# Four-layer transformer forward pass with several attention kinds and MLPs

A Trainium2 kernel in Tile, and a series of changes to it. Each change is traced through the code, then its result is given.

The kernel keeps 512 tokens as four blocks of 128 rows in `x` and computes each layer's projections with fp32 operands split into a rounded part `h` and a remainder `l`, which the Tensor engine multiplies into PSUM banks of the tags S, T, F and O. `to_xT` transposes a normalised token block into the `xT` pair, whose tiles come from the six `r16` slots of pool `big`; weight pairs come from the six `wh` and six `wl` slots of pool `prs`. `dense_a` accumulates all token blocks over the K blocks and evacuates one block after another, while `dense_b` is a generator that starts two units on columns 0 to 256, lets late transposes finish, and then does columns 256 to 512. Attention units are closures that `pipeline` issues with fixed lags, with `extras` and `fills` placed between them. Tile derives the semaphores and slot waits from the reads and writes in code order.

## The inputs

The reference program's inputs, by name, type and shape:

~~~text
x: float32 [1, 512, 1024]
mem: float32 [1, 256, 1024]
mix_norm: float32 [2, 1024]
a_w_in: float32 [1, 1024, 2560]
a_conv_w: float32 [1, 3, 768]
b_w_in: float32 [1, 1024, 1060]
b_q_gain: float32 [1, 64]
kv_norm: float32 [1024]
w_kv_shared: float32 [1024, 768]
k_gain: float32 [3, 64]
cmp_pos: float32 [2, 32, 64]
cmp_w1: float32 [2, 2048, 256]
cmp_w2: float32 [2, 256, 64]
rel_bias: float32 [32, 12]
mem_norm: float32 [1024]
mem_w_kv: float32 [2, 1024, 512]
mem_q_gain: float32 [2, 64]
mem_k_gain: float32 [2, 64]
w_out: float32 [2, 1024, 1024]
mlp_norm: float32 [2, 1024]
w_up: float32 [2, 1024, 4096]
w_down: float32 [2, 4096, 1024]
positions_2: int32 [1, 512]
ln_mix_g_2: float32 [2, 1024]
ln_mix_b_2: float32 [2, 1024]
mla_w_dq_2: float32 [1, 1024, 384]
mla_q_norm_2: float32 [1, 384]
mla_w_uq_2: float32 [1, 384, 1536]
mla_w_dkv_2: float32 [1, 1024, 320]
mla_kv_norm_2: float32 [1, 256]
mla_w_ukv_2: float32 [1, 256, 2048]
mla_w_o_2: float32 [1, 1024, 1024]
diff_w_qkv_2: float32 [1, 1024, 3072]
diff_lambda_q1_2: float32 [1, 64]
diff_lambda_k1_2: float32 [1, 64]
diff_lambda_q2_2: float32 [1, 64]
diff_lambda_k2_2: float32 [1, 64]
diff_subln_2: float32 [1, 128]
diff_w_o_2: float32 [1, 1024, 1024]
ln_ffn_g_2: float32 [2, 1024]
ln_ffn_b_2: float32 [2, 1024]
ffn_w_up_2: float32 [2, 1024, 4096]
ffn_w_down_2: float32 [2, 4096, 1024]
~~~

## The kernel

This version passes the check below. Parts that the changes do not touch are left out, as marked.

~~~python
import math
from contextlib import ExitStack
import numpy as np
import concourse.bass as bass
import concourse.tile as tile
from concourse import mybir
from concourse._compat import with_exitstack
FT = mybir.dt.float32
FR = mybir.dt.float32r
I32 = mybir.dt.int32
AF = mybir.ActivationFunctionType
OP = mybir.AluOpType
AX = mybir.AxisListType
PSUM = bass.MemoryType.PSUM
DRAM = bass.MemoryType.DRAM
P = 128
S = 512
D = 1024
NEG = -1e30
ALPHA = 4.0 ** 0.25
LAMBDA_INIT = 0.8 - 0.6 * math.exp(-0.3)
TWO_PI = 2.0 * math.pi
MAGIC = 12582912.0
NH = 12
MT = 4
@with_exitstack
def model_kernel(ctx: ExitStack, tc: tile.TileContext, I, out, tap=lambda *a: None, stop=0):
    nc = tc.nc
    cst = ctx.enter_context(tc.tile_pool(name="cst", bufs=1))
    strm = ctx.enter_context(tc.tile_pool(name="strm", bufs=3))
    prs = ctx.enter_context(tc.tile_pool(name="prs", bufs=6))
    big = ctx.enter_context(tc.tile_pool(name="big", bufs=6))
    wrk = ctx.enter_context(tc.tile_pool(name="wrk", bufs=5))
    sml = ctx.enter_context(tc.tile_pool(name="sml", bufs=22))
    psp = ctx.enter_context(tc.tile_pool(name="psp", bufs=3, space=PSUM))
    drm = ctx.enter_context(tc.tile_pool(name="drm", bufs=1, space=DRAM))
    def dram(src, off, dims):
        return bass.AP(tensor=src.tensor, offset=src.offset + off, ap=dims)
    def w4(name="w4"):
        return wrk.tile([P, 1024], FT, name=name, tag="w4")
    def small(w, name="st"):
        t = sml.tile([P, 12], FT, name=name, tag="st")
        return t[:, :w]
    def pair(name="pr"):
        h = prs.tile([P, 1024], FR, name=name + "h", tag="wh")
        l = prs.tile([P, 1024], FR, name=name + "l", tag="wl")
        return h, l
    rot = {"S": 0, "T": 0, "on": True}
    def bank(tag, name):
        return psp.tile([P, 512], FT, name=name, tag=tag, bufs=2)
# ... lines 51 to 54 left out
    def bankS(name="ps"):
        return turn("S", name)
    def bankT(name="pt"):
        return turn("T", name)
    def bankF(name="pf"):
        return bank("F", name)
    def bankB(name="po"):
        return bank("O", name)
    def bankST(name="pp"):
        return bankS(name + "s"), bankT(name + "t")
    def order(later, earlier):
        tc.add_manual_dep(
# ... lines 67 to 69 left out
    def mm(o, a, b, start, stop):
        return nc.tensor.matmul(o, a, b, start=start, stop=stop, skip_group_check=True)
    def split(h, l, src, scale=None):
        if scale is None:
            nc.scalar.activation(h, src, AF.Copy)
            nc.vector.tensor_sub(l, src, h.bitcast(FT))
        else:
            nc.scalar.activation(h, src, AF.Copy, scale=scale)
            nc.vector.scalar_tensor_tensor(l, src, scale, h.bitcast(FT), op0=OP.mult, op1=OP.subtract)
    ident = cst.tile([P, P], FT, name="ident")
# ... lines 80 to 82 left out
    mhalf = cst.tile([P, 16], FT, name="mhalf")
# ... lines 84 to 86 left out
    x = cst.tile([P, MT, D], FT, name="x")
    def r16(name, dtype=FR):
        return big.tile([P, 4096], dtype, name=name, tag="r16")
    def new_xT(name="xT"):
        return tuple(r16(name + c).rearrange("p (k n) -> p k n", k=8) for c in "hl")
    def bcast_row(src, off, n, name="gb"):
        t = wrk.tile([P, 1024], FT, name=name, tag="gb", bufs=2)
# ... lines 94 to 102 left out
    def wraw(segs):
        raw = strm.tile([P, 1024], FT, name="raw", tag="raw")
# ... lines 105 to 111 left out
    def wload(segs, ncols, gain=None):
# ... lines 113 to 119 left out
        return h, l
    def wcols(src, ld, k, c0, n, base=0):
        return wload([(0, (n,), dram(src, base + k * P * ld + c0, [[ld, P], [1, n]]))], n)
    def wblk(src, ld, k0, nk, c0, n, base=0):
        h, l = wload([(0, (nk, n), dram(src, base + k0 * P * ld + c0, [[ld, P], [P * ld, nk], [1, n]]))], nk * n)
        return (h[:, :nk * n].rearrange("p (k n) -> p k n", k=nk),
                l[:, :nk * n].rearrange("p (k n) -> p k n", k=nk))
    def wblk_segs(src, ld, k0, nk, c0, n, base=0):
        return [(0, (nk, n), dram(src, base + k0 * P * ld + c0, [[ld, P], [P * ld, nk], [1, n]]))]
    def dense_a(nK, lhs, weights, chunks, evac, tail=4, ntok=MT, late=None, ahead=3, hook=None):
        nch = len(chunks)
        dst = {}
        def alloc(t):
            if t in dst:
                return
            if nch == 2:
                if t == 0:
                    rot["S"] = rot["T"] = 0
                dst[t] = list(bankST("acc")) if t < 3 else [bankB("acc"), bankB("acc")]
            else:
                dst[t] = [bankT("acc") if t % 2 else bankS("acc")]
        W = {}
        def step(k, t, cs=range(nch)):
            alloc(t)
            wh, wl = W[k]
            lh, ll = lhs(k, t)
            for a, b, st, sp in ((lh, wh, k == 0, False), (lh, wl, False, False), (ll, wh, False, k == nK - 1)):
                for c in cs:
                    c0, c1 = chunks[c]
                    mm(dst[t][c][:, :c1 - c0], a, b[:, c0:c1], st, sp)
        head = max(0, nK - tail)
        k0 = 0
        if late is not None:
            k0 = min(ahead, nK)
            for k in range(k0):
                W[k] = weights(k)
            for t in range(ntok):
                if t == 2:
                    late()
                for k in range(k0):
                    step(k, t)
        for k in range(k0, head):
            W[k] = weights(k)
            for t in range(ntok):
                step(k, t)
        k0 = max(k0, head)
        for k in range(k0, nK):
            W[k] = weights(k)
        if hook:
            hook()
        for t in range(ntok):
            if nch == 2 and t == ntok - 1:
                for c in range(2):
                    for k in range(k0, nK):
                        step(k, t, (c,))
            else:
                for k in range(k0, nK):
                    step(k, t)
            evac(t, [dst[t][c][:, :c1 - c0] for c, (c0, c1) in enumerate(chunks)])
    def dense_b(xh, xl, nK, nU, weights, late, early, pre=None, early_late=None):
        def part_first(ps, its, a, b):
            firsts = []
            for p in range(3):
                for k in range(nK):
                    w, xx = its[k // 4][p // 2], (xh, xl, xh)[p]
                    for m in range(2):
                        i = mm(ps[m][:, a:b], w[:, k % 4, m * P:(m + 1) * P], xx[:, k, a:b],
                               p == 0 and k == 0, p == 2 and k == nK - 1)
                        if p == 0 and k == 0:
                            firsts.append(i)
            return firsts
        def part(ps, its, a, b, after):
            firsts = []
            for m in range(2):
                for k in range(nK):
                    wh, wl = its[k // 4]
                    ch = wh[:, k % 4, m * P:(m + 1) * P]
                    cl = wl[:, k % 4, m * P:(m + 1) * P]
                    i = mm(ps[m][:, a:b], ch, xh[:, k, a:b], k == 0 and a == 0, False)
                    if k == 0:
                        if after:
                            order(i, after[m])
                        firsts.append(i)
                    mm(ps[m][:, a:b], ch, xl[:, k, a:b], False, False)
                    mm(ps[m][:, a:b], cl, xh[:, k, a:b], False, k == nK - 1)
            return firsts
        W = dict(pre or {})
        def load(u):
            if u < nU and u not in W:
                W[u] = [weights(u, k0) for k0 in range(0, nK, 4)]
        st = []
        for u in range(2):
            load(u)
            if u == 1 and early_late:
                early_late()
            ps = bankST("pu")
            if pre and u in pre:
                st.append((ps, part_first(ps, W[u], 0, 256)))
            else:
                st.append((ps, part(ps, W[u], 0, 256, None)))
        late()
        for u, (ps, f) in enumerate(st):
            part(ps, W[u], 256, 512, f)
            if u == 1 and early:
                load(2)
            yield ps
        for u in range(2, nU):
            load(u)
            ps = bankST("pu")
            part(ps, W[u], 0, 512, None)
            if early:
                load(u + 1)
            yield ps
    def to_xT(xT, t, src, late=False):
        ts_ = slice(t * P, (t + 1) * P)
        for a, ps in enumerate((bankB("xt"), bankB("xt")) if late else bankST("xt")):
            for k in range(4):
                c0 = (4 * a + k) * P
                nc.tensor.transpose(ps[:, k * P:(k + 1) * P], src[:, c0:c0 + P], ident)
            ks_ = slice(4 * a, 4 * a + 4)
            split(xT[0][:, ks_, ts_], xT[1][:, ks_, ts_], ps.rearrange("p (k n) -> p k n", k=4))
    def rms_rstd(src, n=D, eps=1e-6):
# ... lines 242 to 245 left out
    def rms_norm(src, gb):
        r = rms_rstd(src)
        xn = w4("xn")
        if gb is None:
            nc.vector.tensor_scalar(xn, src, r, None, op0=OP.mult)
        else:
# ... lines 252 to 267 left out
    def layer_norm(t, ps, gb, bb, alpha=ALPHA, dst=None):
# ... lines 269 to 280 left out
        for c in (slice(0, 512), slice(512, D)) if dst is not None else (slice(0, D),):
            nc.vector.scalar_tensor_tensor(xt[:, c], xg[:, c], r, bb[:, c], op0=OP.mult, op1=OP.add)
            if dst is not None:
                nc.sync.dma_start(dst[:, c], xt[:, c])
    def head_norm(dst, src, nh, eps=1e-6, np_=P):
        sq = w4("hsq")[:np_]
        nc.scalar.activation(sq[:, :nh * 64], src, AF.Square)
        ss = small(nh, "hss")[:np_]
        nc.vector.reduce_sum(ss, sq[:, :nh * 64].rearrange("p (h d) -> p h d", d=64), axis=AX.X)
        r = rstd_of(ss, nh, 64, eps)
        nc.vector.tensor_tensor(dst.rearrange("p (h d) -> p h d", d=64),
                                src.rearrange("p (h d) -> p h d", d=64),
                                r[:, :, None].to_broadcast([np_, nh, 64]), op=OP.mult)
# ... lines 294 to 304 left out
    G = cst.tile([P, P], FT, name="G")
    def params():
        rows = cst.tile([P, P], FT, name="rows", tag="rows")
# ... lines 308 to 326 left out
    def gcol(key, i=0, p0=0, p1=P):
        return G[p0:p1, r0[key] + i:r0[key] + i + 1]
# ... lines 329 to 334 left out
                nc.scalar.activation(dst[0:64], src, AF.Copy, scale=g_in)
                nc.vector.scalar_tensor_tensor(dst[64:128], src, g_lo, dst[0:64].bitcast(FT),
                                               op0=OP.mult, op1=OP.subtract)
            else:
                nc.scalar.activation(dst[0:64], src, AF.Copy)
                nc.vector.tensor_sub(dst[64:128], src, dst[0:64].bitcast(FT))
    def pipeline(units, lags, extras=None, fills=None, started=0, post=None):
        extras, fills = extras or {}, fills or {}
        end = len(units) + max(lags)
        assert max(list(extras) + list(fills) + [0]) < end
        for s in range(min(list(extras) + [0]), end):
            for e in extras.get(s, ()):
                e()
            for i, lag in enumerate(lags):
                if (started if i == 0 else 0) <= s - lag < len(units):
                    units[s - lag][i]()
            for e in fills.get(s, ()):
                e()
            if post:
                post()
    def soft_half(half, scores, bias, scale):
        sp = [bankS("sp"), bankS("sp")]
        z = w4("z").rearrange("p (b n) -> p b n", b=2)
        mx, sm, rc = small(2, "mx"), small(2, "sm"), small(2, "rc")
        for b in range(2):
            i = 2 * half + b
# ... lines 361 to 371 left out
    def nkeys(i):
        return (i + 1) * P
# ... lines 374 to 376 left out
    def mask_of(i):
        return cmask[:, 384 - i * P:512]
# ... lines 379 to 382 left out
    def probs_T(half, z):
# ... lines 384 to 387 left out
        for a in range(half + 1):
            T = bankT("pT")
# ... lines 390 to 401 left out
        return tile_of
    def av(o, vs, pt, nkt, first=True, last=True):
        for kt in range(nkt):
            vh, vl = vs(kt)
            ph, pl = pt(kt)
            mm(o, vh, ph, first and kt == 0, False)
            mm(o, vh, pl, False, False)
            mm(o, vl, ph, False, last and kt == nkt - 1)
    def av_stack(o, vs, pt, nkt, first=True, last=True):
        for kt in range(nkt):
            ph, pl = pt(kt)
            mm(o, vs(kt), ph, first and kt == 0, False)
            mm(o, vs(kt), pl, False, last and kt == nkt - 1)
    def unstack(h, l, o, tmp):
        nc.scalar.activation(tmp, o[64:128], AF.Copy)
        nc.vector.tensor_add(tmp, o[0:64], tmp)
        nc.scalar.activation(h, tmp, AF.Copy)
        nc.gpsimd.tensor_tensor(l, tmp, h.bitcast(FT), op=OP.subtract)
# ... lines 420 to 425 left out
    def mem_kv(L, mT):
        ks, v = pair("mkv")
        ks = ks.rearrange("p (h n) -> p h n", h=4)
        v = v.rearrange("p (t h s d) -> p t h s d", t=2, h=4, s=2)
        its = {}
        def weights(k):
            if k % 2 == 0:
                its[k // 2] = wblk(I["mem_w_kv"], 512, k, 2, 0, 512, base=L * D * 512)
            h, l = its[k // 2]
            return h[:, k % 2, :], l[:, k % 2, :]
        kn = w4("kn").rearrange("p (t n) -> p t n", t=2)
        def evac(t, ps):
            head_norm(kn[:, t, :256], ps[0][:, :256], 4)
            split(v[:, t, :, 0, :], v[:, t, :, 1, :], ps[0][:, 256:].rearrange("p (h d) -> p h d", h=4))
        dense_a(8, lambda k, t: (mT[0][:, k, t * P:(t + 1) * P], mT[1][:, k, t * P:(t + 1) * P]),
                weights, [(0, 512)], evac, ntok=2)
        def finish():
            T = bankB("mkT").rearrange("p (a n) -> p a n", a=2)
            for t in range(2):
                for a in range(2):
                    nc.tensor.transpose(T[:, a, t * P:(t + 1) * P], kn[:, t, a * P:(a + 1) * P], ident)
            kv = ks.rearrange("p (a b) n -> p a b n", b=2)
            stack(kv[:, :, 0, :], kv[:, :, 1, :], T, f"mkg{L}")
            return ks, v
        return finish
    def mem_attention(L, qm, ks, v, oT):
        qs = []
        for a in range(2):
            T = bankB("mqT"), bankB("mqT")
            dup_T(T, dup_heads(qm[:, :, a * P:(a + 1) * P]))
            h, l = pair("mq")
            h, l = (v.rearrange("p (b n) -> p b n", b=2) for v in (h, l))
            for b in range(2):
                split(h[:, b, :], l[:, b, :], T[b], gcol(f"mqg{L}"))
            qs.append((h, l))
        units = []
        for i in range(0, MT, 2):
            for a in range(2):
                st = {}
                def first(i=i, a=a, st=st):
                    qh, ql = qs[a]
                    mx, sm, rc = small(4, "mmx"), small(4, "msm"), small(4, "mrc")
                    z = w4("mz").rearrange("p (a n) -> p a n", a=4)
                    for b in range(2):
                        sp = bankS("ms").rearrange("p (i n) -> p i n", i=2)
                        prev = None
                        for d in range(2):
                            qc = slice((i + d) * P, (i + d + 1) * P)
                            m1 = mm(sp[:, d, :], qh[:, b, qc], ks[:, 2 * a + b, :], d == 0, False)
                            if prev is not None:
                                order(m1, prev)
                            prev = mm(sp[:, d, :], ql[:, b, qc], ks[:, 2 * a + b, :], False, d == 1)
                        nc.vector.tensor_reduce(mx[:, 2 * b:2 * b + 2], sp, axis=AX.X, op=OP.max, negate=True)
                        for d in range(2):
                            c = 2 * b + d
                            nc.scalar.activation(z[:, c, :], sp[:, d, :], AF.Exp, bias=mx[:, c:c + 1],
                                                 accum_out=sm[:, c:c + 1])
                    nc.vector.reciprocal(rc, sm)
                    for d in range(4):
                        nc.gpsimd.tensor_scalar(z[:, d, :], z[:, d, :], rc[:, d:d + 1], 1.0, op0=OP.mult, op1=OP.mult)
                    st["z"] = z
                def second(i=i, a=a, st=st):
                    c0 = i * P
                    h, l = pair("mpt")
                    for b in range(2):
                        T = bankT("mT")
                        for kt in range(2):
                            for d in range(2):
                                o = kt * 256 + d * P
                                nc.tensor.transpose(T[:, o:o + P], st["z"][:, 2 * b + d, kt * P:(kt + 1) * P], ident)
                        split(h[:, b * 512:(b + 1) * 512], l[:, b * 512:(b + 1) * 512], T)
                    h, l = (v.rearrange("p (b k n) -> p b k n", b=2, k=2) for v in (h, l))
                    for b in range(2):
                        ob = bankB("mo")[:, :256]
                        av_stack(ob, lambda kt: v[:, kt, 2 * a + b].rearrange("p s d -> p (s d)"), lambda kt: (h[:, b, kt], l[:, b, kt]), 2)
                        p0 = slice(b * 64, b * 64 + 64)
                        unstack(oT[0][p0, 6 + a, c0:c0 + 256], oT[1][p0, 6 + a, c0:c0 + 256], ob, st["z"][p0, b, :])
                units.append((first, second))
        return units
    def xT_lhs(xT):
        return lambda k, t: (xT[0][:, k, t * P:(t + 1) * P], xT[1][:, k, t * P:(t + 1) * P])
    def wrounds(src, ld, c0, n, key=None):
        its = {}
        nk = 1024 // n
        def weights(k):
            b = k // nk
            if b not in its:
                m = min(nk, 8 - b * nk)
                its[b] = wload([(0, (m, n), dram(src, b * nk * P * ld + c0, [[ld, P], [P * ld, m], [1, n]]))], m * n,
# ... lines 515 to 517 left out
            return h[:, a:a + n], l[:, a:a + n]
        return weights
    def mem_q(xT, weights, hook=None):
        qm = w4("qm").rearrange("p (t n) -> p t n", t=MT)
        dense_a(8, xT_lhs(xT), weights, [(0, 256)], tail=8,
                evac=lambda t, ps: head_norm(qm[:, t, :], ps[0], 4), hook=hook)
        return qm
    C2 = [(0, 512), (512, 1024)]
    def w_out(src, base, oT, after, ks=range(8)):
        lhs = xT_lhs(oT)
        dense_a(len(ks), lambda k, t: lhs(ks[k], t), lambda k: wcols(src, D, ks[k], 0, D, base=base), C2, after)
    def w_out_part(src, base, oT, ks, alpha=None):
        lhs = xT_lhs(oT)
        todo = []
        W = {}
        def load(c, k):
            if c < 2 and (c, k) not in W:
                h, l = wblk(src, D, k, 2, c * 512, 512, base=base)
                for a in range(2):
                    W[c, k + a] = h[:, a, :], l[:, a, :]
        for c in range(2):
            for t in range(MT):
                def unit(c=c, t=t):
                    if t == 0:
                        for k in ks[::2]:
                            load(c, k)
                    if t == 2:
                        load(c + 1, ks[0])
                    ps = bankF("wo")
                    for k in ks:
                        (xh, xl), (wh, wl) = lhs(k, t), W[c, k]
                        mm(ps, xh, wh, k == ks[0], False)
                        mm(ps, xh, wl, False, False)
                        mm(ps, xl, wh, False, k == ks[-1])
                    xc = x[:, t, c * 512:(c + 1) * 512]
                    if alpha is None:
                        nc.vector.tensor_add(xc, xc, ps)
                    else:
                        nc.vector.scalar_tensor_tensor(xc, xc, alpha, ps, op0=OP.mult, op1=OP.add)
                todo.append(unit)
        return todo
    def seven(buf, k0, src, base, first, alpha):
        a11, a12, a21, a22 = (buf[:, 4 * k:4 * k + 4, 256 * t:256 * t + 256] for t, k in ((0, 0), (0, 1), (1, 0), (1, 1)))
        slots = [r16("rw", FT).rearrange("p (s k n) -> p s k n", s=4, k=2) for _ in range(2)]
# ... lines 562 to 565 left out
        def load(b, kh, nh):
            for i in range(2):
                nc.sync.dma_start(b[i], dram(src, base + (k0 + 4 * kh + 2 * i) * P * D + nh * 512,
                                             [[D, P], [P * D, 2], [1, 512]]))
# ... lines 570 to 619 left out
        def loads():
            load(b11, 0, 0)
            load(b12, 0, 1)
        return loads, [product("A", b11, a11, lambda: load(b22, 1, 1), True, 0, 0),
                       product("B", b11, "s", op5, True, 1, 1),
                       product("A", b11, "s", op6, False, 0, 1),
                       product("B", b22, "s", op3, False, 0, 1),
                       product("A", b12, "s3", op7, False, 1, 1),
                       product("B", b21, a12, None, True, 0, 0),
                       product("A", b21, a22, lambda: minus(b21, b21, b11), False, 1, 0)]
    def mlp(L, box, w_up, w_down, after, hook=None, tail=3, alpha=None):
        xT = box["xT"]
        wd = L * 4096 * D
        ups = dense_b(xT[0], xT[1], 8, 16,
                      lambda u, k0: wblk(w_up, 4096, k0, 4, u * 256, 256, base=L * D * 4096), lambda: None, True, early_late=box["late"])
        rot["on"] = False
        todo = []
        last = []
        r2 = None
        for u in range(16):
            if u % 4 == 0:
# ... lines 641 to 643 left out
                r2 = r16("r2", FT).rearrange("p (k n) -> p k n", k=8)
            ps = next(ups)
            rr = w4("rr").rearrange("p (a n) -> p a n", a=2)
            for m in range(2):
# ... lines 648 to 650 left out
            for _ in range(2 if u % 4 < 3 else 1):
                if todo:
                    operands, products, evacuation = todo.pop(0)
                    operands()
                    for e in last:
# ... lines 656 to 658 left out
        for e in last:
            e()
        rot["on"] = True
        rs = {}
        def lhs(k, t):
            if k not in rs:
                if hook:
                    h, l = pair("r")
                    h, l = (v.rearrange("p (a n) -> p a n", a=2) for v in (h, l))
                else:
                    if k == 0:
                        rs["t"] = new_xT("r")
                    h, l = (v[:, k:k + 2, :] for v in rs["t"])
                split(h, l, r2[:, k:k + 2, :])
                rs[k], rs[k + 1] = (h[:, 0], l[:, 0]), (h[:, 1], l[:, 1])
            return rs[k][0][:, t * P:(t + 1) * P], rs[k][1][:, t * P:(t + 1) * P]
        dense_a(8, lhs, lambda k: wcols(w_down, D, 24 + k, 0, D, base=wd), C2, after, tail=tail, hook=hook)
    rope_tab = {}
    def rotary():
# ... lines 678 to 699 left out
        tabs = cst.tile([P, 576], FT, name="tabs", tag="vk")
# ... lines 701 to 711 left out
    def rope(dst, src, t, nh, nf, key):
# ... lines 713 to 723 left out
        nc.vector.tensor_tensor(dst[:, :, :2 * nf], a, b, op=OP.add)
    def a_segs(u, k0):
        return wblk_segs(I["a_w_in"], 2560, k0, 4, (768, 1536, 0)[u % 3] + u // 3 * 256, 256)
    def halves(t):
# ... lines 728 to 737 left out
    cbias = cst.tile([P, NH * 56], FT, name="cbias", tag="bias").rearrange("p (h m) -> p h m", h=NH)
    gd = drm.tile([NH, 640], FT, name="gd")
# ... lines 740 to 792 left out
    for t in range(2, MT):
        rs0.append(rms_rstd(x[:, t, :]))
    nc.vector.tensor_sub(prw[2][1], raws[2], prw[2][0].bitcast(FT))
    norm_in(2, 1)
    split(*prw[3], wraw(a_segs(1, 4)))
    norm_in(3, 1)
    def tables():
        pc = bankB("cb")
        for m in range(31):
            o = 640 + 16 * (30 - m)
            nc.tensor.transpose(pc[:, m * NH:(m + 1) * NH], gs[:, o:o + P], ident[0:NH, 0:NH])
        nc.vector.tensor_copy(cbias[:, :, 0:31].rearrange("p h m -> p m h"),
                              pc[:, :31 * NH].rearrange("p (m h) -> p m h", h=NH))
    pre = {u: [halves(prw[2 * u + a]) for a in range(2)] for u in range(2)}
    oT = new_xT("oT")
    zu = dense_b(xT[0], xT[1], 8, 9,
                 lambda u, k0: wblk(I["a_w_in"], 2560, k0, 4, (768, 1536, 0)[u % 3] + u // 3 * 256, 256),
                 lambda: to_xT(xT, 3, xl[3], True), True, pre,
                 lambda: to_xT(xT, 2, xl[2]))
    m0 = {}
    def side(n):
        if n == 0:
            m0["m"] = mem_norms()
        if n == 1:
            mT = r16("mT").rearrange("p (s k n) -> p s k n", s=2, k=8)
            m0["T"] = mT[:, 0], mT[:, 1]
            for t in range(2):
                to_xT(m0["T"], t, m0["m"][t])
            m0["q"] = mem_q(xT, wrounds(I["a_w_in"], 2560, 2304, 256))
        if n == 2:
            m0["kv"] = mem_kv(0, m0["T"])
        if n == 3:
            m0["u"] = mem_attention(0, m0["q"], *m0["kv"](), oT)
            m0["u"][0][0]()
        if 4 <= n <= 6:
            m0["u"][n - 3][0]()
            m0["u"][n - 4][1]()
        if n == 6:
            m0["kv1"] = mem_kv(1, m0["T"])
        if n == 7:
            m0["u"][3][1]()
            m0["kv1"] = m0["kv1"]()
            tables()
    for j in range(3):
        pc = next(zu)
        if j == 0:
            params()
# ... lines 840 to 842 left out
        side(3 * j)
        pu = next(zu)
        for m in range(2):
            nc.vector.tensor_tensor(cs[:, m, :], pu[m], cs[:, m, :], op=OP.mult)
# ... lines 847 to 874 left out
    def load_cw():
        cw.extend(r16("cw" + c).rearrange("p (k n) -> p k n", n=256) for c in "hl")
        for k in range(0, 16, 4):
            raw = strm.tile([P, 1024], FT, name="raw", tag="raw").rearrange("p (k n) -> p k n", k=4)
# ... lines 879 to 889 left out
    vk = cst.tile([P, 576], FR, name="vk", tag="vk")
    kcs = kvn[:, 2048:2176].rearrange("p (s n) -> p s n", s=2)
    vcs = vk[:, :512].rearrange("p (g j s d) -> p g j s d", g=2, j=2, s=2)
    def evac_kv(c0, b):
        def evac(t, ps):
            if c0:
                nc.scalar.activation(kvt[:, t, 0:256], ps[0][:, :256], AF.Copy)
            head_norm(kvt[:, t, 256 + b * P:256 + (b + 1) * P], ps[0][:, c0:c0 + P], 2)
            split(vv[:, t, b, :, 0, :], vv[:, t, b, :, 1, :],
                  ps[0][:, c0 + P:c0 + 2 * P].rearrange("p (g d) -> p g d", g=2))
        return evac
# ... lines 901 to 905 left out
    def stack_keys(b):
        T = bankB("kT"), bankB("kT")
        dup_T(T, dup_heads(kvt[:, :, 256 + b * P:256 + (b + 1) * P]))
        for g in range(2):
            split(kd[:, b, g, 0, :], kd[:, b, g, 1, :], T[g], gcol(f"kg{b + 1}"))
    def compress(b):
# ... lines 912 to 952 left out
        T = bankB("hT")
# ... lines 954 to 956 left out
        if b == 0:
# ... lines 958 to 964 left out
            T = bankB("kcT")
# ... lines 966 to 988 left out
    extras = {}
    def at(step, fn):
        extras.setdefault(step, []).append(fn)
    nq = [kvn[:, 2176:3712], None]
    for n_, u in enumerate((4, 5, 0, 1, 2, 3)):
        g = u // 3
        pu = {}
        def prep1(u=u, g=g, pu=pu, n_=n_):
# ... lines 997 to 999 left out
            T = bankT("qT")
# ... lines 1001 to 1005 left out
            strip = wrk.tile([P, 2, S], FT, name="strip", tag="gb", bufs=2)
# ... lines 1007 to 1045 left out
        def prep3(u=u, pu=pu):
            z = pu["z"]
            T = bankT("cT")
# ... lines 1049 to 1057 left out
        for j in range(2):
            for half in range(2):
                pts = {}
                for b in range(2):
                    st = {}
                    def first(u=u, g=g, j=j, half=half, b=b, st=st, pu=pu):
                        def scores(o, i):
                            nn = o.shape[-1]
                            for s in range(2):
                                mm(o, pu["q"][:, j, i * P:(i + 1) * P], kd[:, b, g, s, :nn], s == 0, s == 1)
                        z, rc = soft_half(half, scores, lambda i: falling(pu["strip"][:, j, :nkeys(i)]), 1.0)
                        hcol = (2 * u + j) * 3 + 1 + b
                        scale_half(half, z, rc, [gates[:, 2 * half + a, hcol:hcol + 1] for a in range(2)])
                        st["z"] = z
                    def turned(half=half, st=st):
                        st["pt"] = probs_T(half, st["z"])
                    def second(u=u, g=g, j=j, half=half, b=b, st=st, pu=pu, pts=pts):
                        pt = st["pt"]
                        if b == 0:
                            pts["o"] = bankB("no")[:, :256]
                        ob = pts["o"]
                        av_stack(ob, lambda kt: vv[:, kt, b, g].rearrange("p s d -> p (s d)"), pt, 2 * half + 2,
                                 first=b == 0, last=False)
                        if b == 1:
                            c0 = half * 256
                            mm(ob, vcs[:, g, j].rearrange("p s d -> p (s d)"), pu["pc"][:, c0:c0 + 256], False, True)
                            p0 = slice(j * 64, j * 64 + 64)
                            unstack(*(o[p0, u, c0:c0 + 256].rearrange("p (t n) -> p t n", t=2) for o in oT),
                                    ob.rearrange("p (t n) -> p t n", t=2),
                                    qt[p0, 2 * half:2 * half + 2, u * P:(u + 1) * P])
                    units.append((first, turned, second))
    rnd = [wrounds(I["w_kv_shared"], 768, 0, 512, "kvn"), wrounds(I["w_kv_shared"], 768, 512, 256, "kvn"),
           wrounds(I["b_w_in"], 1060, 804, 256, "mixn"), wrounds(I["b_w_in"], 1060, 512, 292, "mixn"),
           *(wrounds(I["b_w_in"], 1060, c * 256, 256, "mixn") for c in range(2))]
    def rnd_pre(n, ks=(0, 2)):
        return lambda: [rnd[n](k) for k in ks]
    dense_a(8, xT_lhs(xT), rnd[0], [(0, 512)], evac_kv(256, 0), late=box2["late"], ahead=4, hook=rnd_pre(1))
    dense_a(8, xT_lhs(xT), rnd[1], [(0, 256)], evac_kv(0, 1), tail=8, hook=rnd_pre(2))
    next(c0_)
    next(c1_)
    qm = mem_q(xT, rnd[2], rnd_pre(3, (0, 3)))
    next(c0_)
    kd = r16("kd").rearrange("p (b g s n) -> p b g s n", b=2, g=2, s=2)
    qtv = r16("qt", FT)
    qt = qtv[:, :MT * 768].rearrange("p (t n) -> p t n", t=MT)
    gates = qtv[:, 3072:3216].rearrange("p (t n) -> p t n", t=MT)
    stack_keys(0)
    dense_a(8, xT_lhs(xT), rnd[3], [(0, 292)], evac_q2)
    next(c1_)
    for e in extras.pop(-5):
        e()
    next(c0_)
    rnd_pre(4, (0, 4))()
    next(c1_)
    next(c0_)
    next(c1_)
    units[0][0]()
    stack_keys(1)
    dense_a(8, xT_lhs(xT), rnd[4], [(0, 256)], lambda t, ps: head_norm(qt[:, t, 0:256], ps[0], 4))
    for e in extras.pop(-3):
        e()
    rnd_pre(5, (0, 4))()
    dense_a(8, xT_lhs(xT), rnd[5], [(0, 256)], lambda t, ps: head_norm(qt[:, t, 256:512], ps[0], 4))
    oT = new_xT("oT")
    tap("qt", qt)
    tap("gates", gates)
    tap("vcs", vcs.bitcast(FT))
    tap("cbias", cbias)
    mu = []
    at(1, lambda: mu.extend(mem_attention(1, qm, *m0["kv1"], oT)))
    for n in range(4):
        at(2 * n + 3, lambda n=n: mu[n][0]())
        at(3 * n + 5, lambda n=n: mu[n][1]())
    fills = {}
    for n, e in enumerate(w_out_part(I["w_out"], D * D, oT, (4, 5, 6, 7))):
        fills[18 + 4 * n] = [e]
    at(50, lambda: rot.update(on=False))
    pipeline(units, (0, 2, 3), extras, fills, 1)
    rot["on"] = True
    tap("oT1h", oT[0].bitcast(FT))
    tap("oT1l", oT[1].bitcast(FT))
    after, box = next_xT(res_norm(bcast_row(I["mlp_norm"], D, D)))
    w_out(I["w_out"], D * D, oT, after, range(4))
    tap("x2", x)
# ... lines 1142 to 1144 left out
    after, box2 = next_xT(norm)
    mlp(1, box, I["w_up"], I["w_down"], after)
    xT = box2["xT"]
    tap("x3", x)
# ... lines 1149 to 1151 left out
    def ln_rows(kind, L):
        return (bcast_row(I[f"ln_{kind}_g_2"], L * D, D), bcast_row(I[f"ln_{kind}_b_2"], L * D, D))
    def ln_next(rows_, alpha=ALPHA):
        def norm(t, ps):
            layer_norm(t, ps, *rows_, alpha)
            return x[:, t, :]
        return next_xT(norm)
    cmask = cst.tile([P, NH * 56], FT, name="cmask", tag="bias")[:, :512]
# ... lines 1160 to 1209 left out
        def evac(t, ps):
            rope(qr[:, t, :].rearrange("p (h d) -> p h d", d=64), ps[0].rearrange("p (h d) -> p h d", d=64),
                 t, 4, 32, "mla")
# ... lines 1213 to 1215 left out
    for hp in range(4):
# ... lines 1217 to 1227 left out
        def queries(hp=hp, gp=gp):
            T = bankT("qpT")
# ... lines 1230 to 1236 left out
        for hh in range(2):
# ... lines 1238 to 1255 left out
            for half in range(2):
                st = {}
                def first(hp=hp, hh=hh, half=half, st=st, ph=ph, gp=gp):
                    (qkh, qkl), qp = ph["qk"], gp["qp"]
                    def scores(o, i):
                        nn = o.shape[-1]
                        qs_ = slice(i * P, (i + 1) * P)
                        mm(o, qkh[:, qs_], qkh[:, 512:512 + nn], True, False)
                        mm(o, qkh[:, qs_], qkl[:, 512:512 + nn], False, False)
                        mm(o, qkl[:, qs_], qkh[:, 512:512 + nn], False, False)
                        mm(o, qp[:, hh, qs_], kps[:, 0, :nn], False, False)
                        mm(o, qp[:, hh, qs_], kps[:, 1, :nn], False, True)
                    z, rc = soft_half(half, scores, mask_of, 192.0 ** -0.5)
                    scale_half(half, z, rc)
                    st["z"] = z
                def turned(half=half, st=st):
                    st["pt"] = probs_T(half, st["z"])
                def second(h=h, hh=hh, half=half, st=st, gp=gp):
                    pt = st["pt"]
                    ob = bankB("lo")[:, :256]
                    v = gp["v"]
                    hc = slice(hh * P, (hh + 1) * P)
                    av(ob, lambda kt: (v[:, 0, kt, hc], v[:, 1, kt, hc]), pt, 2 * half + 2)
                    c0 = half * 256
                    split(oT[0][:, h, c0:c0 + 256], oT[1][:, h, c0:c0 + 256], ob)
# ... lines 1281 to 1305 left out
    nlam = cst.tile([P, 1], FT, name="nlam")
    nc.vector.tensor_tensor(nlam, lp[:, 1:2], lp[:, 0:1], op=OP.subtract)
    nc.vector.tensor_scalar(nlam, nlam, -LAMBDA_INIT, None, op0=OP.add)
    ones = cst.tile([P, P], FT, name="ones", tag="rows")
# ... lines 1310 to 1315 left out
    def diff_round(r, bank):
# ... lines 1317 to 1320 left out
        for part in range(3):
            for t in range(MT):
                def unit(part=part, t=t):
# ... lines 1324 to 1342 left out
                    if t == MT - 1:
                        rope_all(qk[:, part].rearrange("p t (h d) -> p t h d", d=64))
                todo.append(unit)
        return qk, v, todo
    def rope_all(v):
# ... lines 1348 to 1350 left out
        for c in range(2):
            nc.vector.tensor_tensor(w[:, 1, :, :, c * 8:(c + 1) * 8], v[:, :, :, (1 - c) * 8:(2 - c) * 8],
                                    ss[:, :, None, c * 8:(c + 1) * 8].to_broadcast([P, MT, 4, 8]), op=OP.mult)
        nc.vector.tensor_tensor(v[:, :, :, :16], w[:, 0], w[:, 1], op=OP.add)
    rot["on"] = False
    rounds = [diff_round(0, lambda t: (bankS, bankT, bankS, bankT)[t]("df"))]
    for n in (0, 1, 2, 4, 5, 6, 3, 7, 8, 9, 10, 11):
        if n == 3:
            box2["late"]()
        rounds[0][2][n]()
    oT = new_xT("oT")
    units = []
    extras = {}
    fills = {}
    for r in range(1, 4):
        def fill(r=r, n=0):
            if n == 0:
                rounds.append(diff_round(r, lambda t: bankF("df")))
            for e in rounds[r][2][3 * n:3 * n + 3]:
                e()
        for n in range(4):
            fills[4 * (r - 1) + n] = [lambda r=r, n=n: fill(r, n)]
    for n, e in enumerate(w_out_part(I["diff_w_o_2"], 0, oT, range(4), ALPHA)):
        fills.setdefault(10 + n, []).append(e)
    pend = []
    for h in range(8):
        ph = {}
        def head(h=h, ph=ph):
            qk, ph["v"], _ = rounds[h // 2]
            hc = slice(h % 2 * P, (h % 2 + 1) * P)
            T = bankST("dqT")
# ... lines 1382 to 1385 left out
            T = bankB("dkT")
            for t in range(MT):
                nc.tensor.transpose(T[:, t * P:(t + 1) * P], qk[:, 1, t, hc], ident)
            k2 = wrk.tile([P, 2, S], FR, name="dk", tag="gb", bufs=2)
            stack(k2[:, 0, :], k2[:, 1, :], T, None)
            ph["q"], ph["k"] = (qh, ql), k2
        for half in range(2):
            st = {}
            def first(h=h, half=half, st=st, ph=ph):
                (qh, ql), k2 = ph["q"], ph["k"]
                zs = []
                for s in range(2):
                    def scores(o, i):
                        nn = o.shape[-1]
                        mm(o, qh[:, s, i * P:(i + 1) * P], k2[:, s, :nn], True, False)
                        mm(o, ql[:, s, i * P:(i + 1) * P], k2[:, s, :nn], False, True)
                    zs.append(soft_half(half, scores, mask_of, 0.125))
                (z1, r1), (z2, r2) = zs
                scale_half(half, z2, r2, (nlam, nlam))
                for b in range(2):
                    nq = (2 * half + b + 1) * P
                    nc.vector.scalar_tensor_tensor(z1[:, b, :nq], z1[:, b, :nq], r1[:, b:b + 1], z2[:, b, :nq],
                                                   op0=OP.mult, op1=OP.add)
                st["z"] = z1
            def turned(half=half, st=st):
                st["pt"] = probs_T(half, st["z"])
            def second(h=h, half=half, st=st, ph=ph):
                pt = st["pt"]
                ob = bankB("do")
                v = ph["v"]
                hc = slice(h % 2 * P, (h % 2 + 1) * P)
                av(ob[:, :256], lambda kt: (v[:, 0, kt, hc], v[:, 1, kt, hc]), pt, 2 * half + 2)
                w = w4("dn").rearrange("p (a n) -> p a n", a=4)
                nc.scalar.activation(w[:, 0, :], ob[:, :256], AF.Square)
                for b in range(2):
                    mm(ob[:, 256 + b:257 + b], w[:, 0, b * P:(b + 1) * P], ones[:, 0:1], True, True)
                r = rstd_of(ob[:, 256:258], 2, P, 1e-6)
                def third():
                    for b in range(2):
                        nc.tensor.transpose(ob[:, 256 + b * P:256 + (b + 1) * P], r[:, b:b + 1].to_broadcast([P, P]), ident)
                    nc.scalar.activation(w[:, 2, :], ob[:, 256:], AF.Copy)
                    nc.vector.tensor_tensor(w[:, 3, :], ob[:, :256], w[:, 2, :], op=OP.mult)
                    c0 = half * 256
                    split(oT[0][:, h, c0:c0 + 256], oT[1][:, h, c0:c0 + 256], w[:, 3, :], gcol("sub"))
                pend.append(third)
            units.append((first, turned, second))
        at(2 * h - 1, head)
    def finish(keep=1):
        while len(pend) > keep:
            pend.pop(0)()
    pipeline(units, (0, 1, 2), extras, fills, post=finish)
    finish(0)
    rot["on"] = True
    tap("oT3h", oT[0].bitcast(FT))
    after, box = ln_next(ln_rows("mix", 1), 1.0)
    w_out(I["diff_w_o_2"], 0, oT, after, range(4, 8))
    tap("x6", x)
    rows_ = ln_rows("ffn", 1)
    def after(t, ps):
        layer_norm(t, ps, *rows_, alpha=1.0, dst=out[0, t * P:(t + 1) * P, :])
    mlp(1, box, I["ffn_w_up_2"], I["ffn_w_down_2"], after, tail=4, alpha=ALPHA)
def bucket_onehots():
    def bucket(d):
# ... lines 1449 to 1462 left out
_INS = ['x', 'mem', 'mix_norm', 'a_w_in', 'a_conv_w', 'b_w_in', 'b_q_gain', 'kv_norm', 'w_kv_shared', 'k_gain',
# ... lines 1464 to 1468 left out
def kernel(**inputs):
# ... lines 1470 to 1476 left out
    for name, a in data.items():
        arrays[f"in_{name}_dram"] = a
        I[name] = nc.dram_tensor(f"in_{name}_dram", a.shape, mybir.dt.from_np(a.dtype), kind="ExternalInput").ap()
    out = nc.dram_tensor("out_0_dram", (1, S, D), FT, kind="ExternalOutput").ap()
# ... lines 1481 to 1485 left out
~~~

## The check

Each version is built for the chip and then run in the instruction-level simulator with its race detector on. The run must end, and the outputs must be finite and agree with the reference within bounds. A version can fail by a data race (a PSUM bank conflict among them), a semaphore race, a deadlock, NaN or inf, wrong values, a read of memory that it has not written, or a refusal by the build. The simulator fills memory that was never written with NaN and refuses most reads of bytes that still belong to an earlier tile. Tile gives a tile its slot at its first write; tiles of one tag take their slots in the order in which the code first writes them, while other ready work may be reordered; a deadlock over slots is found when the kernel is built.

## Change 1, to the kernel above

~~~diff
--- before.py
+++ after.py
@@ -211,7 +211,7 @@
         for u in range(2):
             load(u)
             if u == 1 and early_late:
-                early_late()
+                late()
             ps = bankST("pu")
             if pre and u in pre:
                 st.append((ps, part_first(ps, W[u], 0, 256)))
~~~

The change makes `dense_b` call `late()` instead of `early_late()` before its second unit, keeping the later call to `late()`. Two things are to be checked: whether every token block of `xT` is written before `part` reads columns 256 to 512 for the `zu` call, and whether `box["late"]` still runs before `mlp` reads the columns it fills.

`xT` has four token blocks of 128 columns. For `zu`, `late` is `lambda: to_xT(xT, 3, xl[3], True)` and `early_late` is `lambda: to_xT(xT, 2, xl[2])`. With the edit `early_late` is only tested; the call at `u == 1` and the call after the loop both run `late`. Columns 384 to 511 are written twice with the same values. No other printed line transposes `xl[2]` into `xT`, so columns 256 to 383 receive no write.

After the loop, `part(ps, W[u], 256, 512, f)` issues `i = mm(ps[m][:, a:b], ch, xh[:, k, a:b], k == 0 and a == 0, False)`. For unit 0 and `k == 0` this reads 256 columns of `xT[0]`, of which 128 were never written. The read is refused there.

`mlp` passes `lambda: None` as `late` and `box["late"]` as `early_late`. Both calls now run the empty lambda, so no printed line runs `box["late"]` and `mlp` would read columns nobody filled. That is a second fault of the same kind; the first `next(zu)` comes earlier in the program, so the unwritten block of its `xT` is met first.

Verdict: it reads memory that it has not written, or goes out of bounds.

Result: the version read memory that it had not written, or went out of bounds.

~~~text
RuntimeError: Attempt to read data for sbuf tensor xTh_113 (id: 24) accessed memory that's partially uninitialized
~~~

## Change 2, to the kernel above

~~~diff
--- before.py
+++ after.py
@@ -176,7 +176,7 @@
                 for k in range(k0, nK):
                     step(k, t)
             evac(t, [dst[t][c][:, :c1 - c0] for c, (c0, c1) in enumerate(chunks)])
-    def dense_b(xh, xl, nK, nU, weights, late, early, pre=None, early_late=None):
+    def dense_b(xh, xl, nK, nU, weights, late, early, pre=None):
         def part_first(ps, its, a, b):
             firsts = []
             for p in range(3):
@@ -210,8 +210,6 @@
         st = []
         for u in range(2):
             load(u)
-            if u == 1 and early_late:
-                early_late()
             ps = bankST("pu")
             if pre and u in pre:
                 st.append((ps, part_first(ps, W[u], 0, 256)))
@@ -338,7 +336,7 @@
             else:
                 nc.scalar.activation(dst[0:64], src, AF.Copy)
                 nc.vector.tensor_sub(dst[64:128], src, dst[0:64].bitcast(FT))
-    def pipeline(units, lags, extras=None, fills=None, started=0, post=None):
+    def pipeline(units, lags, extras=None, fills=None, started=0):
         extras, fills = extras or {}, fills or {}
         end = len(units) + max(lags)
         assert max(list(extras) + list(fills) + [0]) < end
@@ -350,8 +348,6 @@
                     units[s - lag][i]()
             for e in fills.get(s, ()):
                 e()
-            if post:
-                post()
     def soft_half(half, scores, bias, scale):
         sp = [bankS("sp"), bankS("sp")]
         z = w4("z").rearrange("p (b n) -> p b n", b=2)
@@ -500,7 +496,7 @@
                         av_stack(ob, lambda kt: v[:, kt, 2 * a + b].rearrange("p s d -> p (s d)"), lambda kt: (h[:, b, kt], l[:, b, kt]), 2)
                         p0 = slice(b * 64, b * 64 + 64)
                         unstack(oT[0][p0, 6 + a, c0:c0 + 256], oT[1][p0, 6 + a, c0:c0 + 256], ob, st["z"][p0, b, :])
-                units.append((first, second))
+                units.append((lambda first=first: first(0), lambda first=first: first(1), second))
         return units
     def xT_lhs(xT):
         return lambda k, t: (xT[0][:, k, t * P:(t + 1) * P], xT[1][:, k, t * P:(t + 1) * P])
@@ -631,7 +627,7 @@
         xT = box["xT"]
         wd = L * 4096 * D
         ups = dense_b(xT[0], xT[1], 8, 16,
-                      lambda u, k0: wblk(w_up, 4096, k0, 4, u * 256, 256, base=L * D * 4096), lambda: None, True, early_late=box["late"])
+                      lambda u, k0: wblk(w_up, 4096, k0, 4, u * 256, 256, base=L * D * 4096), box["late"], True)
         rot["on"] = False
         todo = []
         last = []
@@ -662,13 +658,8 @@
         rs = {}
         def lhs(k, t):
             if k not in rs:
-                if hook:
-                    h, l = pair("r")
-                    h, l = (v.rearrange("p (a n) -> p a n", a=2) for v in (h, l))
-                else:
-                    if k == 0:
-                        rs["t"] = new_xT("r")
-                    h, l = (v[:, k:k + 2, :] for v in rs["t"])
+                h, l = pair("r")
+                h, l = (v.rearrange("p (a n) -> p a n", a=2) for v in (h, l))
                 split(h, l, r2[:, k:k + 2, :])
                 rs[k], rs[k + 1] = (h[:, 0], l[:, 0]), (h[:, 1], l[:, 1])
             return rs[k][0][:, t * P:(t + 1) * P], rs[k][1][:, t * P:(t + 1) * P]
@@ -807,8 +798,7 @@
     oT = new_xT("oT")
     zu = dense_b(xT[0], xT[1], 8, 9,
                  lambda u, k0: wblk(I["a_w_in"], 2560, k0, 4, (768, 1536, 0)[u % 3] + u // 3 * 256, 256),
-                 lambda: to_xT(xT, 3, xl[3], True), True, pre,
-                 lambda: to_xT(xT, 2, xl[2]))
+                 lambda: [to_xT(xT, t, xl[t], True) for t in (2, 3)], True, pre)
     m0 = {}
     def side(n):
         if n == 0:
@@ -824,13 +814,15 @@
         if n == 3:
             m0["u"] = mem_attention(0, m0["q"], *m0["kv"](), oT)
             m0["u"][0][0]()
+            m0["u"][0][1]()
         if 4 <= n <= 6:
             m0["u"][n - 3][0]()
-            m0["u"][n - 4][1]()
+            m0["u"][n - 3][1]()
+            m0["u"][n - 4][2]()
         if n == 6:
             m0["kv1"] = mem_kv(1, m0["T"])
         if n == 7:
-            m0["u"][3][1]()
+            m0["u"][3][2]()
             m0["kv1"] = m0["kv1"]()
             tables()
     for j in range(3):
@@ -1126,11 +1118,12 @@
     mu = []
     at(1, lambda: mu.extend(mem_attention(1, qm, *m0["kv1"], oT)))
     for n in range(4):
-        at(2 * n + 3, lambda n=n: mu[n][0]())
-        at(3 * n + 5, lambda n=n: mu[n][1]())
+        for b in range(2):
+            at(4 * n + 2 * b + 3, lambda n=n, b=b: mu[n][b]())
+        at(4 * n + 7, lambda n=n: mu[n][2]())
     fills = {}
     for n, e in enumerate(w_out_part(I["w_out"], D * D, oT, (4, 5, 6, 7))):
-        fills[18 + 4 * n] = [e]
+        fills[21 + 3 * n] = [e]
     at(50, lambda: rot.update(on=False))
     pipeline(units, (0, 2, 3), extras, fills, 1)
     rot["on"] = True
@@ -1354,10 +1347,10 @@
         nc.vector.tensor_tensor(v[:, :, :, :16], w[:, 0], w[:, 1], op=OP.add)
     rot["on"] = False
     rounds = [diff_round(0, lambda t: (bankS, bankT, bankS, bankT)[t]("df"))]
-    for n in (0, 1, 2, 4, 5, 6, 3, 7, 8, 9, 10, 11):
+    for n, e in enumerate(rounds[0][2]):
         if n == 3:
             box2["late"]()
-        rounds[0][2][n]()
+        e()
     oT = new_xT("oT")
     units = []
     extras = {}
@@ -1415,6 +1408,8 @@
                 v = ph["v"]
                 hc = slice(h % 2 * P, (h % 2 + 1) * P)
                 av(ob[:, :256], lambda kt: (v[:, 0, kt, hc], v[:, 1, kt, hc]), pt, 2 * half + 2)
+                while pend:
+                    pend.pop()()
                 w = w4("dn").rearrange("p (a n) -> p a n", a=4)
                 nc.scalar.activation(w[:, 0, :], ob[:, :256], AF.Square)
                 for b in range(2):
@@ -1430,11 +1425,8 @@
                 pend.append(third)
             units.append((first, turned, second))
         at(2 * h - 1, head)
-    def finish(keep=1):
-        while len(pend) > keep:
-            pend.pop(0)()
-    pipeline(units, (0, 1, 2), extras, fills, post=finish)
-    finish(0)
+    pipeline(units, (0, 1, 2), extras, fills)
+    pend.pop()()
     rot["on"] = True
     tap("oT3h", oT[0].bitcast(FT))
     after, box = ln_next(ln_rows("mix", 1), 1.0)
~~~

The change removes the early and post hooks of `dense_b` and `pipeline`, reissues `mem_attention` units in three steps, takes `r` from `pair`, and runs pending `third` calls inside `second`. Two things are to be checked: whether `first(0)` and `first(1)` together compute the scores of the unit's own query rows into `st["z"]`, and whether every `third` runs before its `oT` block is read.

In `mem_attention` the function is declared `def first(i=i, a=a, st=st)`, and `i` is 0 or 2, the unit's first query block. The units now hold `lambda first=first: first(0)` and `lambda first=first: first(1)`. The positional argument replaces `i`. `first(0)` scores query columns 0 to 255, and `first(1)`, through `qc = slice((i + d) * P, (i + d + 1) * P)`, scores columns 128 to 383. Each call computes all four `(b, d)` parts and ends with `st["z"] = z`, so the second call's tile replaces the first's.

`second` keeps its own `i`, with `c0 = i * P`. A unit with `i` = 0 therefore stores attention of queries 128 to 383 into `oT` columns 0 to 255, and a unit with `i` = 2 stores the same queries into columns 256 to 511. Everything read is written, so the numbers are finite but belong to other tokens.

For the `third` calls, unit 7's runs inside unit 8's `second` at step 10, ahead of that step's fill, and the final `pend.pop()()` precedes `w_out`. That place holds; the memory attention output is wrong.

Verdict: it gives wrong values.

Result: the version gave wrong values.

~~~text
output 0 (1, 512, 1024): relative error 1.113e+00 (under 2e-2 is asked for); farthest at (0, 0, 89): 4.110424995422363 for -2.1312830448150635
~~~

## Change 3, to the kernel above

~~~diff
--- before.py
+++ after.py
@@ -662,13 +662,8 @@
         rs = {}
         def lhs(k, t):
             if k not in rs:
-                if hook:
-                    h, l = pair("r")
-                    h, l = (v.rearrange("p (a n) -> p a n", a=2) for v in (h, l))
-                else:
-                    if k == 0:
-                        rs["t"] = new_xT("r")
-                    h, l = (v[:, k:k + 2, :] for v in rs["t"])
+                h, l = pair("r")
+                h, l = (v.rearrange("p (a n) -> p a n", a=2) for v in (h, l))
                 split(h, l, r2[:, k:k + 2, :])
                 rs[k], rs[k + 1] = (h[:, 0], l[:, 0]), (h[:, 1], l[:, 1])
             return rs[k][0][:, t * P:(t + 1) * P], rs[k][1][:, t * P:(t + 1) * P]
~~~

The change makes `lhs` in `mlp` always take its `r` tiles from `pair`, instead of from `new_xT` when there is no `hook`. Two things are to be checked: whether the six `wh` and six `wl` slots hold the tail's `wcols` weights and `r` pairs together at `tail=4`, and whether each `r` pair keeps its slot until the last token block has read it.

With `tail=4` and `nK` = 8, `head` is 4. `dense_a` takes `W[0]` to `W[3]` one by one, and `lhs` adds an `r` pair at `k` = 0 and `k` = 2: six pairs. The loop `for k in range(k0, nK)` then takes `W[4]` to `W[7]`, and `step(4, 0)` and `step(6, 0)` create the `r` pairs for blocks 4, 5 and 6, 7. That is again four plus two, six pairs in six `wh` and six `wl` slots. The earlier six are read only by steps with `k` below 4, and those need no tail tile, so their slots come free without a circle. With the default `tail=3`, three weights and two `r` pairs make five.

A pair has 1024 columns, viewed as two blocks of 512, which matches `r2[:, k:k + 2, :]`. `rs` keeps both blocks, and the last reads are those of token block 3 in `for c in range(2)`. Tile releases a tile only after all its accessors. Both tail `r` pairs are first written during token block 0, before the first `evac`, and `lhs` requests no further pair afterwards. Each pair keeps its bytes until its last matmul.

Verdict: it passes the check.

Result: the version passed the check.

## Change 4, to the kernel above

~~~diff
--- before.py
+++ after.py
@@ -176,7 +176,7 @@
                 for k in range(k0, nK):
                     step(k, t)
             evac(t, [dst[t][c][:, :c1 - c0] for c, (c0, c1) in enumerate(chunks)])
-    def dense_b(xh, xl, nK, nU, weights, late, early, pre=None, early_late=None):
+    def dense_b(xh, xl, nK, nU, weights, late, early, pre=None, early_late=False):
         def part_first(ps, its, a, b):
             firsts = []
             for p in range(3):
@@ -210,14 +210,13 @@
         st = []
         for u in range(2):
             load(u)
-            if u == 1 and early_late:
-                early_late()
             ps = bankST("pu")
             if pre and u in pre:
                 st.append((ps, part_first(ps, W[u], 0, 256)))
             else:
                 st.append((ps, part(ps, W[u], 0, 256, None)))
-        late()
+        if not early_late:
+            late()
         for u, (ps, f) in enumerate(st):
             part(ps, W[u], 256, 512, f)
             if u == 1 and early:
@@ -631,7 +630,7 @@
         xT = box["xT"]
         wd = L * 4096 * D
         ups = dense_b(xT[0], xT[1], 8, 16,
-                      lambda u, k0: wblk(w_up, 4096, k0, 4, u * 256, 256, base=L * D * 4096), lambda: None, True, early_late=box["late"])
+                      lambda u, k0: wblk(w_up, 4096, k0, 4, u * 256, 256, base=L * D * 4096), box["late"], True, early_late=True)
         rot["on"] = False
         todo = []
         last = []
@@ -807,8 +806,7 @@
     oT = new_xT("oT")
     zu = dense_b(xT[0], xT[1], 8, 9,
                  lambda u, k0: wblk(I["a_w_in"], 2560, k0, 4, (768, 1536, 0)[u % 3] + u // 3 * 256, 256),
-                 lambda: to_xT(xT, 3, xl[3], True), True, pre,
-                 lambda: to_xT(xT, 2, xl[2]))
+                 lambda: [to_xT(xT, t, xl[t], True) for t in (2, 3)], True, pre)
     m0 = {}
     def side(n):
         if n == 0:
@@ -1093,9 +1091,9 @@
         return lambda: [rnd[n](k) for k in ks]
     dense_a(8, xT_lhs(xT), rnd[0], [(0, 512)], evac_kv(256, 0), late=box2["late"], ahead=4, hook=rnd_pre(1))
     dense_a(8, xT_lhs(xT), rnd[1], [(0, 256)], evac_kv(0, 1), tail=8, hook=rnd_pre(2))
+    qm = mem_q(xT, rnd[2], rnd_pre(3, (0, 3)))
     next(c0_)
     next(c1_)
-    qm = mem_q(xT, rnd[2], rnd_pre(3, (0, 3)))
     next(c0_)
     kd = r16("kd").rearrange("p (b g s n) -> p b g s n", b=2, g=2, s=2)
     qtv = r16("qt", FT)
@@ -1103,21 +1101,21 @@
     gates = qtv[:, 3072:3216].rearrange("p (t n) -> p t n", t=MT)
     stack_keys(0)
     dense_a(8, xT_lhs(xT), rnd[3], [(0, 292)], evac_q2)
+    next(c0_)
     next(c1_)
+    rnd_pre(4, (0, 4))()
     for e in extras.pop(-5):
         e()
-    next(c0_)
-    rnd_pre(4, (0, 4))()
-    next(c1_)
+    dense_a(8, xT_lhs(xT), rnd[4], [(0, 256)], lambda t, ps: head_norm(qt[:, t, 0:256], ps[0], 4))
     next(c0_)
     next(c1_)
     units[0][0]()
     stack_keys(1)
-    dense_a(8, xT_lhs(xT), rnd[4], [(0, 256)], lambda t, ps: head_norm(qt[:, t, 0:256], ps[0], 4))
+    rnd_pre(5, (0, 4))()
     for e in extras.pop(-3):
         e()
-    rnd_pre(5, (0, 4))()
     dense_a(8, xT_lhs(xT), rnd[5], [(0, 256)], lambda t, ps: head_norm(qt[:, t, 256:512], ps[0], 4))
+    next(c1_)
     oT = new_xT("oT")
     tap("qt", qt)
     tap("gates", gates)
~~~

The change turns `early_late` into a flag that skips `late()` in `dense_b`, sets it for `mlp`, moves both `zu` transposes into `late`, and reorders the `c0_` and `c1_` steps. Two things are to be checked: whether the `xT` blocks that `box["late"]` fills are written before `mlp` reads them, and whether each compression step precedes the readers of its results.

`mlp` hands `dense_b` its `box["late"]` as `late` and sets `early_late=True`. In `dense_b` the lines that made a call at `u == 1` are gone, and the remaining call stands under `if not early_late:`. With the flag true that branch is skipped, and no other printed line calls `box["late"]`. The version it starts from ran it between unit 0's columns 0 to 256 and unit 1, so what it fills lies in columns 256 to 512. The columns that it fills in the `mlp` input keep no write of their own.

`part(ps, W[u], 256, 512, f)` for unit 0 then reads `xh[:, k, a:b]` over all of them. `xT` is a pair of `r16` tiles from pool `big`, whose six slots are reused, so the unwritten columns still hold bytes of an earlier tile. The simulator refuses the read, and a chip would multiply stale data.

The compression place does not decide. `c0_` and `c1_` are each still advanced four times, and the printed matmul that reads `vcs` is in `second`, which `pipeline` issues after the last `next(c1_)`.

Verdict: it reads memory that it has not written, or goes out of bounds.

Result: the version read memory that it had not written, or went out of bounds.

~~~text
RuntimeError: Attempt to read data for sbuf tensor xTh_1830 (id: 236) accessed memory that's potentially conflicting with
  - mT_492 (line 89, id: 71)
~~~
